# A change to a kernel

A Trainium2 kernel in raw Bass. Each change is traced through the code before it is run; then its result is given, and at the end why.

## The inputs

From the reference program:

~~~python
D_MODEL = 1024
BATCH = 1
SEQ = 256
DEPTH = 2
N_MIXERS = 2
N_POOL_GROUPS = 4
POOL_GROUP = D_MODEL // N_POOL_GROUPS
POOL_WINDOWS = (2, 4, 8, 16)
N_HEADS = 16
QK_NOPE = 64
QK_ROPE = 32
V_HEAD = 64
Q_LORA = D_MODEL // 4
KV_LORA = D_MODEL // 8
ROPE_THETA = 10000.0
D_FF = 11 * D_MODEL // 4
Q_BLOCK = 128
EPS = 1e-6
N_MOD = 9
N_POOL_LAYERS = (DEPTH + 1) // 2
N_MLA_LAYERS = DEPTH // 2
ATTN_SCALE = (QK_NOPE + QK_ROPE) ** -0.5
DEPTH_2 = 1
N_HEADS_A = 8
N_KV_HEADS_A = 2
HEAD_DIM_A = 64
IDX_HEADS = 8
IDX_DIM = 64
TOPK_MAX = 256
CONV_CH = 512
CONV_WIDTH = 31
N_MEM = 256
MEM_HEADS = 4
MEM_HEAD_DIM = 128
N_BRANCHES = 3
N_GROUPS = 4
EXPERTS_PER_GROUP = 8
N_EXPERTS = N_GROUPS * EXPERTS_PER_GROUP
TOP_K_INNER = 2
D_FF_EXPERT = 256
IN_COLS = sum(SPLIT_SIZES)
_drawn_inputs = setup_inputs
def setup_inputs(seed=0):
    out = dict(first_inputs(seed))
    for name, value in second_inputs(seed + 1).items():
        if name != "x":
            out[name + "_2"] = value
    return out
def setup_inputs(seed=0):
    import zlib
    import numpy as np
    out = dict(_drawn_inputs(seed))
    spreads = {}
    factors = {'pool_b': 2.883,
     'mla_q_norm': 4.269,
     'g_mix_2': 3.305,
     'b_gate_2': 8.0,
     'g_qa_2': 8.0,
     'g_ka_2': 8.0,
     'g_idx_k_2': 5.437,
     'conv_b_2': 8.0,
     'ln_g_2': 15.05,
     'ln_b_2': 37.712,
     'g_mem_2': 8.0,
     'g_qm_2': 8.0,
     'g_km_2': 8.0,
     'b_rg_2': 64.0,
     'b_re_2': 58.167,
     'g_ffn_2': 7.681}
    for name, (base, spread) in spreads.items():
        noise = np.random.default_rng([zlib.crc32(name.encode()), seed]).standard_normal(out[name].shape)
        drawn = base * np.exp(spread * noise) if base else spread * noise
        out[name] = __import__('jax').numpy.asarray(drawn.astype(out[name].dtype))
    for name, factor in factors.items():
        out[name] = (out[name] * factor).astype(out[name].dtype)
    return out
~~~

## The kernel

This version passes the check below. Parts that the changes do not touch are left out, as marked.

~~~python
from contextlib import ExitStack
import numpy as np
import concourse.bass as bass
from concourse import mybir
F32 = mybir.dt.float32
F32R = mybir.dt.float32r
ACT = mybir.ActivationFunctionType
ALU = mybir.AluOpType
AX_X = mybir.AxisListType.X
P = 128
T = 2
S = 256
D = 1024
KD = D // P
# ... lines 15 to 26 left out
CONVW = 31
# ... lines 28 to 30 left out
class Queues:
    NAMES = ("tensor", "vector", "scalar", "gpsimd", "sync")
# ... lines 33 to 40 left out
        self.last, self.seen = {}, {}
# ... lines 42 to 44 left out
    def wait(self, waits):
# ... lines 46 to 51 left out
        for w in waits:
            if w.value > self.seen.get(w.sem.name, 0):
# ... lines 54 to 58 left out
    def put(self, name, fn, waits, own=True):
# ... lines 60 to 62 left out
        if own and name in self.last and name != "tensor":
            waits.append(self.last[name])
        value = self.values[name].get(index) if self.values else None
        tok = Tok(name, index, self.sems[name], value)
        self.last[name] = tok
# ... lines 68 to 86 left out
def build(nc, I, out_ap):
    ctx = ExitStack()
    with ctx:
        def sb(name, shape, dt=F32):
            return ctx.enter_context(nc.sbuf_tensor(name, shape, dt))
# ... lines 92 to 96 left out
        Q = Queues({n: sem(f"done_{n}") for n in Queues.NAMES})
        def pe(fn, *w):
            return Q.put("tensor", fn, w)
        def dve(fn, *w, own=True):
            return Q.put("vector", fn, w, own)
        def act(fn, *w, own=True):
            return Q.put("scalar", fn, w, own)
        def pool(fn, *w, own=True):
            return Q.put("gpsimd", fn, w, own)
        PS = ctx.enter_context(nc.psum_tensor("banks", [P, 8, 512], F32))
        PB = [PS[:, i, :] for i in range(8)]
        YB = [[0, 1], [2, 3]]
        AB = [4, 5]
        raw = [sb(f"raw{i}", [P, CHUNK]) for i in range(NRAW)]
        uh = [sb(f"uh{i}", [P, UNIT], F32R) for i in range(NUNIT)]
        ul = [sb(f"ul{i}", [P, UNIT], F32R) for i in range(NUNIT)]
        ident = sb("ident", [P, P])
        x = sb("x", [P, T, D])
        hh = sb("hh", [P, KD, S], F32R)
        hl = sb("hl", [P, KD, S], F32R)
        Gs = sb("Gs", [P, 3, D])
        G = [Gs[:, i, :] for i in range(3)]
        bh = sb("bh", [P, 4, S], F32R)
        bl = sb("bl", [P, 4, S], F32R)
        gT_h = [bh[:, 2 * i:2 * i + 2, :] for i in range(2)]
        gT_l = [bl[:, 2 * i:2 * i + 2, :] for i in range(2)]
        sg = sb("sg", [P, T, 256])
        ug = [sb(f"ug{i}", [P, T, 256]) for i in range(2)]
        full = sb("full", [P, 2, 512])
        ab = sb("ab", [P, 6, 2, KD])
        ngc = sb("ngc", [P, 96])
        cc = sb("cc", [P, 48])
        sc = sb("sc", [P, KD])
        st = sb("st", [P, 280])
        comb = Gs[:, 0, 0:64].rearrange("p (t n) -> p t n", t=T)
# ... lines 132 to 138 stand in the diff
            def arena(*shape):
                n = int(np.prod(shape))
                a = AR[:, at[0]:at[0] + n]
                at[0] += n
                assert at[0] <= ARENA, at[0]
                if len(shape) == 2:
                    a = a.rearrange("p (a b) -> p a b", b=shape[1])
                elif len(shape) == 3:
                    a = a.rearrange("p (a b c) -> p a b c", b=shape[1], c=shape[2])
                return a
            chunks = []
            def plan_rows(key, w, k0, kk, c0, n, conv=True):
                v = w.rearrange("(k p) n -> p k n", p=P)[:, k0:k0 + kk, c0:c0 + n]
                chunks.append((key, [(v, kk, n, 0)], kk, n, conv))
            def plan_block(key, w, c0, n, K=KD):
# ... lines 154 to 163 left out
            def plan_ada(i, j):
                w = I["ada_w"][i]
                for k0 in (0, 4):
                    plan_rows(("ada", i, j), w, k0, 4, j * 512, 512, conv=False)
# ... lines 168 to 222 left out
            def pump():
                while nxt[0] < len(chunks) and (nxt[0] < NRAW or nxt[0] - NRAW in chunk_rel):
                    m = nxt[0]
                    key, pcs, kk, n, conv = chunks[m]
# ... lines 227 to 229 left out
                    for v, k_, n_, c0 in pcs:
                        w = v.shape[-1]
                        base += 16
                        tok = Q.dma("sync", lambda e, d=slot[:, :, c0:c0 + w], v=v: e.dma_start(d, v), waits,
# ... lines 234 to 246 left out
            def convert(u):
                m, h, kk, n = units[u]
# ... lines 249 to 268 left out
            later, rate, spent, after_unit = [], [1.5], [0.0], [lambda: None]
# ... lines 270 to 275 left out
            def flush(mark=None):
                while later and not (mark is not None and mark in done_marks):
                    later.pop(0)[1]()
                spent[0] = 0.0
            done_marks = set()
            def put_off(weight, fn):
                later.append((weight, fn))
            def put_mark(mark):
                later.append((0.0, lambda: done_marks.add(mark)))
            def take_unit(key):
# ... lines 286 to 291 left out
                m, h, kk, n = units[u]
# ... lines 293 to 302 left out
            def take_raw(key):
                m = cpos[0]
                k, pcs, kk, n, conv = chunks[m]
                assert k[:len(key)] == key and not conv, (k, key)
                cpos[0] += 1
                return m, raw[m % NRAW][:, 0:kk * n].rearrange("p (k n) -> p k n", n=n), dma_tok[m]
            def give_raw(m, tok):
                chunk_rel[m] = [tok]
                pump()
            def linear(key, K, lhi, llo, lt, banks, first=True, last=True, mid=None):
                k = 0
                tok = None
                while k < K:
                    u, hi, lo, kk, n, ut = take_unit(key)
# ... lines 317 to 319 left out
                    for t in range(T):
                        for j in range(kk):
                            for c in range((n + 511) // 512):
# ... lines 323 to 327 left out
                                s1 = last and k + j == K - 1
# ... lines 329 to 334 left out
                    k += kk
                    step(rate[0])
                    after_unit[0]()
                ahead(upos[0] - 1)
                return tok
            loads = [0]
            def load(dst, src, *w, q="gpsimd"):
# ... lines 342 to 348 stand in the diff
            l2 = []
            r0 = 0
            where = {}
            for nm, rows in (("c", 8), ("mla_q_norm", 2), ("mla_kv_norm", 1), ("g_mix_2", 8), ("conv_b_2", 4),
                             ("ln_g_2", 4), ("ln_b_2", 4), ("g_mem_2", 8), ("g_ffn_2", 8)):
                l2.append(load(stk2[r0:r0 + rows, :], I[nm].rearrange("a (k p) -> (a k) p", p=P), q="scalar"))
                where[nm] = r0
                r0 += rows
            t_n = load(stk1, I["norm_g"].rearrange("i m (k p) -> (i m k) p", p=P), q="scalar")
            t_x = [load(x[:, t, :], I["x"][0, t * P:(t + 1) * P, :], q="scalar") for t in range(T)]
            def col(nm, k):
                return cc[:, where[nm] + k:where[nm] + k + 1]
            tp = pe(lambda e: e.transpose(PB[7][:, 0:r0], stk2[0:r0, :], ident[0:r0, 0:r0]), t_id, l2)
            t_cc = dve(lambda e: e.tensor_copy(cc[:, 0:r0], PB[7][:, 0:r0]), tp)
            t_sc = act(lambda e: e.activation(sc[:, :], cc[:, 0:8], ACT.Silu), t_cc)
            tp = pe(lambda e: e.transpose(PB[6][:, 0:96], stk1, ident[0:96, 0:96]), t_n)
            t_ng = dve(lambda e: e.tensor_copy(ngc[:, :], PB[6][:, 0:96]), tp)
            free[7] = [t_cc]
            free[6] = [t_ng]
            def bcast_row(src, n):
                return src.to_broadcast([P, n])
            g_tok, g_done = {}, {}
            def load_G(s, *w):
                i, m = s // 3, s % 3
                src = I["norm_g"][i, 2 * m + 1:2 * m + 2, :]
                g_tok[s] = load(G[s % 3][:, :], src.to_broadcast([P, D]), *w)
            load_G(0)
            load_G(1)
            load_G(2, t_ng, t_cc)
            t_ab = load(adab[0:36, :], I["ada_b"].rearrange("i (j n) -> (i j) n", n=512), q="scalar")
# ... lines 379 to 399 stand in the diff
                        gc = ngc[:, i * 48 + (s % 3) * 16 + half * 4:i * 48 + (s % 3) * 16 + half * 4 + 4]
# ... lines 401 to 447 stand in the diff
                tv = dve(lambda e: e.tensor_scalar(v, ss, 1.0 / n, EPS, ALU.mult, ALU.add), w)
                ts = act(lambda e: e.activation(r, v, ACT.Sqrt), tv)
                dve(lambda e: e.reciprocal(r, r), ts)
                dve(lambda e: e.tensor_tensor(a, r, r, ALU.mult))
                dve(lambda e: e.tensor_tensor(a, a, v, ALU.mult))
                dve(lambda e: e.tensor_scalar(a, a, -0.5, 1.5, ALU.mult, ALU.add))
                return dve(lambda e: e.scalar_tensor_tensor(dst, r, weight, a, ALU.mult, ALU.mult))
            def row_squares(dst, src, *w):
                o = full[:, :, :].rearrange("p a b -> p (a b)")
                return act(lambda e: e.activation(o, src, ACT.Square, accum_out=dst), w)
            RB = [6, 7, 4, 5]
            rb = [0]
            def to_T(src, K, dst_h, dst_l, scale=None, bias=None, func=None, keep=None, waits=(), wdst=()):
                toks = []
                for k0 in range(0, K, 2):
                    b = RB[rb[0] % 4]
                    rb[0] += 1
                    nk = min(2, K - k0)
                    for k in range(nk):
                        for t in range(T):
                            tp = pe(lambda e, k=k, t=t, b=b: e.transpose(
                                PB[b][:, k * S + t * P:k * S + (t + 1) * P], src(t, k0 + k), ident[:, :]),
                                waits, free[b], t_id)
                    ps = PB[b][:, 0:nk * S].rearrange("p (k n) -> p k n", n=S)
                    H, L = (dst_h[:, k0:k0 + nk, :], dst_l[:, k0:k0 + nk, :]) if dst_h is not None else (None, None)
                    fl = full[:, (k0 // 2) % 2, 0:nk * S].rearrange("p (k n) -> p k n", n=S)
                    if scale is None:
                        th = act(lambda e: e.activation(H, ps, ACT.Copy), tp, wdst)
                        tl = dve(lambda e: e.tensor_tensor(L, ps, H.bitcast(F32), ALU.subtract), th)
                        fr = [th, tl]
                    elif func is None:
                        if keep is not None:
                            fl = keep[:, k0:k0 + nk, :]
                        for k in range(nk):
                            sc_, bi_ = scale(k0 + k), (bias(k0 + k) if bias is not None else 0.0)
                            tf = dve(lambda e: e.tensor_scalar(fl[:, k, :], ps[:, k, :], sc_, bi_, ALU.mult, ALU.add),
                                     tp, wdst)
                        fr = [tf]
                        if H is None:
                            toks += [[tf]] * nk
                            free[b] = fr
                            continue
                        th = act(lambda e: e.activation(H, fl, ACT.Copy), tf)
                        tl = dve(lambda e: e.tensor_tensor(L, fl, H.bitcast(F32), ALU.subtract), th)
                    else:
                        for k in range(nk):
                            sc_, bi_ = scale(k0 + k), bias(k0 + k)
                            tf = act(lambda e: e.activation(fl[:, k, :], ps[:, k, :], func, bias=bi_, scale=sc_),
                                     tp, wdst)
                        th = act(lambda e: e.activation(H, fl, ACT.Copy))
# ... lines 498 to 502 left out
            def prenorm(waits=(), src=None, dst=None):
                src = x if src is None else src
                dst = xn if dst is None else dst
                for t in range(T):
                    ta = row_squares(st[:, 4 + t:5 + t], src[:, t, :], waits[t:t + 1] if len(waits) == T else waits)
                rstd(st[:, 6:8], st[:, 4:6], D, ta)
                for t in range(T):
                    tk = dve(lambda e: e.tensor_scalar(dst[:, t, :], src[:, t, :], st[:, 6 + t:7 + t], None,
# ... lines 511 to 515 left out
            def pre(s, keep=None, split=True):
                wd = [Q.last["tensor"]]
                flush()
                tk = prenorm(x_tok)
                toks = to_T(rows_xn, KD, hh if split else None, hl, scale=lambda k: ab[:, s, 0, k:k + 1],
                            bias=lambda k: ab[:, s, 1, k:k + 1],
                            keep=keep, waits=[tk], wdst=wd + ab_tok[s])
                last_pe_xn[:] = [Q.last["tensor"]]
                return toks
            def post(s, src, weight, waits, psum=True):
# ... lines 526 to 529 left out
                if psum:
                    t0 = row_squares(st[:, 4:5], src(0), waits)
# ... lines 532 to 534 left out
                else:
                    for t in range(T):
                        t1 = row_squares(st[:, 4 + t:5 + t], src(t), waits)
# ... lines 538 to 554 left out
            def ffn_like(nb, kin, kout, toks, between, combine=None):
                def spread(b):
                    i = b % 2
                    for f in range(2):
                        for t in range(T):
                            tp = pe(lambda e, f=f, t=t: e.transpose(
# ... lines 561 to 579 left out
                for b in range(nb):
                    i = b % 2
                    tok = linear(kin(b), KD, lh, ll, toks, [[AB[0]], [AB[1]]], mid=(lambda b=b: spread(b - 1)) if b else None)
                    for t in range(T):
                        ta = act(lambda e, t=t: e.activation(sg[:, t, :], PB[AB[t]][:, 0:256], ACT.Silu), tok, ff["sg"])
                        if combine is None:
                            td = dve(lambda e, t=t: e.tensor_tensor(ug[i][:, t, :], sg[:, t, :], PB[AB[t]][:, 256:512],
                                                                   ALU.mult), ta, ff["ugfree"][i])
                        else:
                            td = dve(lambda e, t=t: e.scalar_tensor_tensor(
# ... lines 590 to 623 left out
            t_pb = load(pbb, I["pool_b"].rearrange("a g n -> a (g n)").to_broadcast([P, D]))
            t_ps = load(psb, I["pool_scale"].to_broadcast([P, D]))
# ... lines 626 to 629 left out
            t_mem = load(mrow, I["mem_2"][0].rearrange("(t p) n -> p t n", p=P), x_tok)
            pre(1, keep=hp[:, :, 8:264], split=False)
            tk = prenorm([t_mem], mrow, mrow)
            mtoks = to_T(lambda t, k: mrow[:, t, k * P:(k + 1) * P], KD, hh, hl,
                         scale=lambda k: col("g_mem_2", k), waits=[tk], wdst=[Q.last["tensor"]])
            mtr = [Q.last["tensor"]]
            zt = []
            for g in range(4):
                src = hp[:, 2 * g:2 * g + 2, :]
                n = 272
                for m in range(g + 1):
                    sh = 1 << m
                    n -= sh
                    dst = (sA, sB)[m % 2]
                    dve(lambda e, dst=dst, src=src, n=n, sh=sh: e.tensor_tensor(
                        dst[:, :, 0:n], src[:, :, 0:n], src[:, :, sh:sh + n], ALU.add))
                    src = dst
                o = 8 - (1 << g)
                z = zT[:, 2 * g:2 * g + 2, :]
                dve(lambda e, z=z, src=src, o=o, g=g: e.tensor_tensor(
                    z, src[:, :, o:o + S], rc[:, g:g + 1, :].to_broadcast([P, 2, S]), ALU.mult), t_rc, mtr)
                zt.append(dve(lambda e, z=z, g=g: e.tensor_tensor(z, z, hp[:, 2 * g:2 * g + 2, 8:264], ALU.subtract)))
            tok = linear(("kv",), KD, lh, ll, mtoks, [[4], [5]])
            tok2 = linear(("kv",), KD, lh, ll, mtoks, [[0], [2]])
            for t in range(T):
                tk = act(lambda e: e.activation(KM[:, t, :], PB[4 + t], ACT.Copy), tok)
                free[4 + t] = [tk]
# ... lines 657 to 663 stand in the diff
                    b = YB[t][g // 2]
                    for k in range(2):
                        tp = pe(lambda e, g=g, t=t, k=k, b=b: e.matmul(
                            PB[b][:, (g % 2) * 256:(g % 2) * 256 + 256], zT[:, 2 * g + k, t * P:(t + 1) * P],
                            w[:, 2 * g + k, :], start=(k == 0), stop=(k == 1)), zt[g], dt, free[b])
            give_raw(m, tp)
            for t in range(T):
                for h in range(2):
                    b = YB[t][h]
                    o = yp[:, t, h * 512:(h + 1) * 512]
                    td = dve(lambda e, o=o, b=b, h=h: e.tensor_tensor(o, PB[b][:, :], pbb[:, h * 512:(h + 1) * 512],
                                                                     ALU.add), tp, t_pb)
# ... lines 676 to 682 stand in the diff
                x1, x2 = v[:, :, 0:half], v[:, :, half:2 * half]
                c = cos.unsqueeze(1).to_broadcast([P, nh, half])
                s = sin.unsqueeze(1).to_broadcast([P, nh, half])
                a, b = tmp[0], tmp[1]
                a = a[:, 0:nh * half].rearrange("p (h d) -> p h d", d=half)
# ... lines 688 to 693 left out
                return dve(lambda e: e.tensor_tensor(x2, x2, b, ALU.add))
            def attention(nh, hd, vd, qrow, krow, kshare, vrow, orow, scale, tq, bufs, mask=None, extra=None):
# ... lines 696 to 699 left out
                sums = st[:, 64:64 + 2 * nh]
                result = []
                cp = {}
                def zero(h):
                    i = h % 2
                    for t in range(T):
                        pe(lambda e, t=t: e.transpose(PB[6][0:hd, t * P:(t + 1) * P], qrow(h, t), ident[:, :]),
                           tq, free[6])
                    for t in range(T):
                        tp = pe(lambda e, t=t: e.transpose(PB[6][0:hd, S + t * P:S + (t + 1) * P], krow(h // kshare, t),
                                                           ident[:, :]))
                    tc = act(lambda e: e.activation(qk[i][0:hd, :], PB[6][0:hd, :], ACT.Copy), tp, fq[i])
                    free[6] = [tc]
                    cp[h] = tc
                def one(h):
                    i = h % 2
                    b = AB[i]
                    tc = cp[h]
                    for t in range(T):
                        ts = pe(lambda e, t=t: e.matmul(PB[b][:, t * S:(t + 1) * S], qk[i][0:hd, t * P:(t + 1) * P],
                                                        qk[i][0:hd, S:2 * S], start=True, stop=True), tc, free[b])
                    fq[i] = [ts]
                    if mask is not None:
                        sv = sm[i].rearrange("p (t n) -> p t n", n=S)
                        tm = dve(lambda e: e.tensor_tensor(sv, PB[b][:, :].rearrange("p (t n) -> p t n", n=S), mask,
                                                           ALU.add), ts)
                        free[b] = [tm]
                    else:
                        sv = PB[b][:, :].rearrange("p (t n) -> p t n", n=S)
                    m2 = mx[:, 2 * i:2 * i + 2]
                    dve(lambda e: e.tensor_reduce(m2, sv, AX_X, ALU.max), ts)
                    tm = dve(lambda e: e.tensor_scalar(m2, m2, -scale, None, ALU.mult))
                    for t in range(T):
                        te = act(lambda e, t=t: e.activation(pr[i][:, t * S:(t + 1) * S], sv[:, t, :], ACT.Exp,
                                                             bias=m2[:, t:t + 1], scale=scale,
                                                             accum_out=sums[:, 2 * h + t:2 * h + t + 1]), tm, fp[i])
                    if mask is None:
                        free[b] = [te]
                    ex[h] = te
                def two(h):
                    i = h % 2
                    for c in range(2):
                        for t in range(T):
                            tp = pe(lambda e, c=c, t=t: e.transpose(
# ... lines 744 to 806 left out
            for t in range(T):
                td = dve(lambda e, t=t: e.tensor_copy(lat[:, t, :], PB[AB[t]][:, 0:416]), tok)
                free[AB[t]] = [td]
                for c, (a, n) in enumerate(((0, 256), (256, 128))):
                    ts = act(lambda e, t=t, c=c, a=a, n=n: e.activation(
                        full[:, 1, 0:n], lat[:, t, a:a + n], ACT.Square,
                        accum_out=st[:, 10 + 2 * c + t:11 + 2 * c + t]), td)
# ... lines 814 to 819 left out
            for k in range(3):
                b = 6 if k < 2 else 7
                for t in range(T):
                    tp = pe(lambda e, k=k, t=t, b=b: e.transpose(
                        PB[b][:, (k % 2) * S + t * P:(k % 2) * S + (t + 1) * P], lat[:, t, k * P:(k + 1) * P],
                        ident[:, :]), td, free[b])
                dst = cqT[:, k, :] if k < 2 else ckT
# ... lines 827 to 831 left out
            for k in range(2):
                m, w, dt = take_raw(("uq",))
                for t in range(T):
                    for c in range(3):
                        tp = pe(lambda e, k=k, t=t, c=c, w=w: e.matmul(
# ... lines 837 to 851 left out
            for nm, tgt in (("mla_w_uk", 0), ("mla_w_uv", 1)):
                m, w, dt = take_raw((nm,))
                for t in range(T):
                    for c in range(2):
                        b = YB[t][c]
                        tp = pe(lambda e, t=t, c=c, w=w, b=b: e.matmul(
# ... lines 858 to 863 left out
                        else:
                            tk = act(lambda e, t=t, c=c, b=b: e.activation(vr[:, t, c * 512:(c + 1) * 512], PB[b][:, :],
                                                                          ACT.Copy), tp)
                        free[b] = [tk]
                give_raw(m, tp)
            for t in range(T):
                rope(lat[:, t, 384:416].rearrange("p (h d) -> p h d", h=1), T, 1, 16, ropeC[:, 0, t, :], ropeC[:, 1, t, :],
                     tmpA, t_rp)
                dve(lambda e, t=t: e.tensor_copy(krv[:, t, :, 64:96],
                                                 lat[:, t, 384:416].unsqueeze(1).to_broadcast([P, 16, 32])))
                tk2 = rope(qrv[:, t, :, 64:96], T, 16, 16, ropeC[:, 0, t, :], ropeC[:, 1, t, :], tmpA, ta)
            att = attention(16, 96, 64, lambda h, t: qrv[:, t, h, :], lambda h, t: krv[:, t, h, :], 1,
                           lambda c, h: vr[:, c, h * 64:(h + 1) * 64],
                           lambda t: orow_a[:, t, :].rearrange("p (h d) -> p h d", d=64),
                           96 ** -0.5, [tk, tk2], (qk, pr, pT, None, st[:, 96:100]))
            flush()
            wd = [Q.last["tensor"]]
            toks = to_T(lambda t, k: orow_a[:, t, k * P:(k + 1) * P], KD, hh, hl,
                        waits=att, wdst=wd)
            tok = linear(("mo",), KD, lh, ll, toks, YB)
# ... lines 884 to 886 left out
            QK = arena(T, 19, 64)
            V = arena(T, 128)
            QM = arena(T, 4, 128)
            wi = arena(T, 8)
            gqk = arena(3, 64)
            gqm = arena(2, 128)
            rp32 = arena(2, T, 32)
            cw = arena(4, CONVW)
            uT = arena(4, 286)
            mask = arena(T, S)
# ... lines 897 to 903 stand in the diff
            yc = G[0].rearrange("p (k n) -> p k n", n=S)
            ht = G[2]
            qk = [flat2(ug[0][:, :, :]), flat2(ug[1][:, :, :])]
            pT = [ht[:, 0:512], ht[:, 512:1024]]
            KMv = KM.rearrange("p t (h d) -> p t h d", d=P)
            base = list(x_tok)
            tgn = [load(gqk[:, i:i + 1, :], I[nm].unsqueeze(0).to_broadcast([P, 1, 64]), base)
                   for i, nm in enumerate(("g_qa_2", "g_ka_2", "g_idx_k_2"))]
            tgn += [load(gqm[:, i, :], I[nm].to_broadcast([P, 128]), base) for i, nm in enumerate(("g_qm_2", "g_km_2"))]
            t_rp = load(rp32, I["rope32_c"].rearrange("p (a t d) -> p a t d", a=2, t=2), base)
            t_cm = load(mask, I["cap_c"].rearrange("p (t n) -> p t n", n=S), base)
            cwr = om[0:CONVW, 0, :]
            t_bg = load(adab[0:6, :], I["b_gate_2"].rearrange("a (j n) -> (a j) n", n=512), base)
            tk = prenorm(x_tok)
            toks = to_T(rows_xn, KD, hh, hl, scale=lambda k: col("g_mix_2", k), waits=[tk], wdst=[Q.last["tensor"]])
            t_cw = load(cwr, I["conv_w_2"][0].rearrange("j a n -> j (a n)"), Q.last["tensor"])
            tz = dve(lambda e: e.memset(uT[:, :, 0:30], 0.0), base)
            def norm_steps(v, nh, hd, gains, waits):
                ss, rr = st[:, 20:20 + 2 * nh], st[:, 42:42 + 2 * nh]
                def squares(t):
                    tmp = ht[:, 0:nh * hd].rearrange("p (h d) -> p h d", d=hd)
                    dve(lambda e: e.tensor_tensor(tmp, v(t), v(t), ALU.mult), waits)
                    dve(lambda e: e.tensor_reduce(ss[:, t * nh:(t + 1) * nh], tmp, AX_X, ALU.add))
                def scaled(t):
                    dve(lambda e: e.tensor_tensor(v(t), v(t), rr[:, t * nh:(t + 1) * nh].unsqueeze(2)
                                                  .to_broadcast([P, nh, hd]), ALU.mult))
                def gained(t, a, n, g):
                    dve(lambda e: e.tensor_tensor(v(t)[:, a:a + n, :], v(t)[:, a:a + n, :],
                                                  g.to_broadcast([P, n, hd]), ALU.mult), tgn)
                for t in range(T):
                    put_off(nh * hd * 2.1e-3, lambda t=t: squares(t))
                put_off(1.5, lambda: rstd(rr, ss, hd))
# ... lines 936 to 948 left out
            def ix_copy(h):
                i = h % 2
                src = (lambda t: QK[:, t, 10, :]) if h < 0 else (lambda t: QK[:, t, 11 + h, :])
                dst = pr[0][0:64, 0:S] if h < 0 else qk[i][0:64, 0:S]
                for t in range(T):
                    tp = pe(lambda e: e.transpose(PB[6][0:64, t * P:(t + 1) * P], src(t), ident[:, :]),
# ... lines 955 to 957 left out
            def ix_score(h):
# ... lines 959 to 964 left out
                ta = act(lambda e: e.activation(pT[h % 2], PB[b], ACT.Relu, scale=0.125), ts, ix.get(("d", h - 2)),
                         Q.last["vector"] if h < 2 else [])
                free[b] = [ta]
                for t in range(T):
# ... lines 969 to 971 left out
                    else:
                        td = dve(lambda e: e.scalar_tensor_tensor(
                            score[:, t, :], rl[:, t, :], wi[:, t, h:h + 1], score[:, t, :], ALU.mult, ALU.add), ta)
                ix["d", h] = td
            def index_steps():
                put_off(0.0, lambda: ix_copy(-1))
                for h in range(9):
# ... lines 979 to 983 left out
                    put_off(0.8, go)
                put_off(0.6, lambda: dve(lambda e: e.tensor_tensor(score, score, mask, ALU.min), t_cm))
                for r in range(8):
                    for t in range(T):
                        def mark(t=t):
                            m8 = st[:, 260 + 8 * t:268 + 8 * t]
                            dve(lambda e: e.max(m8, score[:, t, :]))
                            dve(lambda e: e.match_replace(score[:, t, :], m8, score[:, t, :], MARK))
                        put_off(0.8, mark)
                def to_mask():
                    dve(lambda e: e.tensor_scalar(score, score, MARK, None, ALU.is_equal))
                    dve(lambda e: e.scalar_tensor_tensor(mask, mask, 0.0, score, ALU.is_gt, ALU.mult))
                    ix["mask"] = dve(lambda e: e.tensor_scalar(mask, mask, -1.0, -NEG, ALU.add, ALU.mult))
# ... lines 997 to 1007 stand in the diff
            fill = []
            def filler(n):
                for _ in range(n):
                    if fill:
                        conv_done[0] = conv_taps(*fill.pop(0))
            conv_done = [None]
# ... lines 1014 to 1018 left out
            def conv_transposes():
                for k in range(4):
                    tp = pe(lambda e: e.transpose(PB[7][:, k * 32:k * 32 + CONVW], cwr[:, k * P:(k + 1) * P],
                                                  ident[0:CONVW, 0:CONVW]), t_cw, free[7])
                tc = dve(lambda e: e.tensor_copy(cw, PB[7][:, 0:128].rearrange("p (k j) -> p k j", j=32)[:, :, 0:CONVW]),
                         tp)
                free[7] = [tc]
                tcw = tc
                for k0 in (0, 2):
                    b = 6 if k0 else 5
                    for k in range(2):
                        for t in range(T):
                            tp = pe(lambda e: e.transpose(
                                PB[b][:, k * S + t * P:k * S + (t + 1) * P], ca[:, t, (k0 + k) * P:(k0 + k + 1) * P],
                                ident[:, :]), t_u, free[b])
                    tc = act(lambda e: e.activation(
# ... lines 1035 to 1049 stand in the diff
                    src = PB[b]
                    if n_ == 0:
                        tk = act(lambda e: e.activation(ca[:, t, :], src, ACT.Copy), tok)
                    elif n_ == 1:
                        tk = act(lambda e: e.activation(full[:, t, :], src, ACT.Sigmoid), tok)
                        t_u = dve(lambda e: e.tensor_tensor(ca[:, t, :], ca[:, t, :], full[:, t, :], ALU.mult), tk)
                    elif n_ == 2:
                        act(lambda e: e.activation(QK[:, t, 10, :], src[:, 0:64], ACT.Copy), tok, base)
                        tk = act(lambda e: e.activation(wi[:, t, :], src[:, 64:72], ACT.Copy, scale=8 ** -0.5), tok)
                    elif n_ == 3:
                        tk = act(lambda e: e.activation(QK[:, t, 11:19, :], f64(src), ACT.Copy), tok)
                    elif n_ == 4:
                        tk = act(lambda e: e.activation(QK[:, t, 0:8, :], f64(src), ACT.Copy), tok)
                    elif n_ == 5:
                        act(lambda e: e.activation(QK[:, t, 8:10, :], f64(src[:, 0:128]), ACT.Copy), tok)
                        tk = act(lambda e: e.activation(V[:, t, :], src[:, 128:256], ACT.Copy), tok)
                    else:
                        tk = act(lambda e: e.activation(QM[:, t, :, :], src.rearrange("p (h d) -> p h d", d=128),
                                                        ACT.Copy), tok)
# ... lines 1069 to 1105 left out
            btoks = to_T(lambda t, k: om[:, t, k * P:(k + 1) * P], 4, bh, bl, waits=ix["att"],
                         wdst=[Q.last["tensor"]])
            norm_steps(lambda t: QM[:, t, :, :], 4, 128, [(0, 4, gqm[:, 0:1, :])], tqm)
            norm_steps(lambda t: KMv[:, t, :, :], 4, 128, [(0, 4, gqm[:, 1:2, :])], base)
            def go_m():
                ix["mem"] = attention(
# ... lines 1112 to 1114 left out
                    128 ** -0.5, [Q.last["vector"]], (qk, pr, pT, None, st[:, 96:100]), extra=lambda: filler(3))
                put_mark("mem")
            put_off(0.0, go_m)
# ... lines 1118 to 1120 left out
            flush("mem")
            def branch(btoks, g, gt):
                tb = linear(("br",), 4, lbh, lbl, btoks, YB)
                tks = []
                for c in range(2):
                    for t in range(T):
                        b = YB[t][c]
                        o = gt(c, t)
                        tk = dve(lambda e: e.tensor_tensor(o, o, PB[b], ALU.mult), tg[g, c], tb)
                        free[b] = [tk]
                        if g != 0:
                            tk = dve(lambda e: e.tensor_tensor(ga[:, c, t, :], ga[:, c, t, :], o, ALU.add))
                        filler(1)
                return tk
            fill_rate[0] = 3
            after_unit[0] = lambda: filler(fill_rate[0])
            branch(btoks, 0, lambda c, t: ga[:, c, t, :])
            btoks = to_T(lambda t, k: om[:, t, k * P:(k + 1) * P], 4, bh, bl, waits=ix["mem"],
                         wdst=[Q.last["tensor"]])
# ... lines 1140 to 1146 stand in the diff
                                                  ident[:, :]), tcv, free[6 + t])
            for t in range(T):
                s6, s2 = st[:, 20 + 8 * t:26 + 8 * t], st[:, 40 + 2 * t:42 + 2 * t]
                dve(lambda e: e.bn_stats(s6, PB[6 + t]), tp)
                dve(lambda e: e.bn_aggr(s2, s6))
                dve(lambda e: e.tensor_copy(st[:, 50 + t:51 + t], s2[:, 1:2]))
            rstd(st[:, 52:54], st[:, 50:52], 1)
            for t in range(T):
                tk = dve(lambda e: e.tensor_scalar(om[:, t, :], PB[6 + t], st[:, 40 + 2 * t:41 + 2 * t],
                                                   st[:, 52 + t:53 + t], ALU.subtract, ALU.mult),
                         Q.last["tensor"])
                free[6 + t] = [tk]
            btoks = to_T(lambda t, k: om[:, t, k * P:(k + 1) * P], 4, bh, bl, scale=lambda k: col("ln_g_2", k),
                         bias=lambda k: col("ln_b_2", k), func=ACT.Silu, waits=[tk], wdst=[Q.last["tensor"], tk])
            tk = branch(btoks, 1, lambda c, t: gc[:, c, t, :])
            toks = to_T(lambda t, k: ga[:, k // 4, t, (k % 4) * P:(k % 4 + 1) * P], KD, hh, hl,
                        waits=[tk], wdst=[Q.last["tensor"]])
            tok = linear(("wo",), KD, lh, ll, toks, YB)
            for t in range(T):
                for h in range(2):
                    xs = x[:, t, h * 512:(h + 1) * 512]
                    tk = dve(lambda e, xs=xs, t=t, h=h: e.tensor_tensor(xs, xs, ypsum(t, h), ALU.add), tok)
# ... lines 1169 to 1171 left out
            hf = arena(KD, S)
            wr = arena(KD, 36)
            rbias = arena(36)
            tw = [load(wr[:, :, 0:4], I["w_rg_2"][0].rearrange("(k p) n -> p k n", p=P), x_tok),
                  load(wr[:, :, 4:36], I["w_re_2"][0].rearrange("(k p) n -> p k n", p=P), x_tok),
                  load(rbias[:, 0:4], I["b_rg_2"].to_broadcast([P, 4]), x_tok),
                  load(rbias[:, 4:36], I["b_re_2"].to_broadcast([P, 32]), x_tok)]
            tie = arena(8)
# ... lines 1180 to 1183 left out
            toks = to_T(rows_xn, KD, hh, hl, scale=lambda k: col("g_ffn_2", k),
                        keep=hf, waits=[tk], wdst=[Q.last["tensor"], tk])
            for t in range(T):
                for k in range(KD):
                    tp = pe(lambda e, t=t, k=k: e.matmul(PB[7][:, t * 64:t * 64 + 36], hf[:, k, t * P:(t + 1) * P],
                                                         wr[:, k, :], start=(k == 0), stop=(k == KD - 1)),
                            toks[k], tw, free[7])
            for t in range(T):
# ... lines 1192 to 1198 left out
                ta = act(lambda e, gl=gl, ngm=ngm, gs=gs, z=z: e.activation(z[:, 8:12], gl, ACT.Exp, bias=ngm, scale=1.0,
                                                                       accum_out=gs), tn)
# ... lines 1201 to 1218 left out
                tn = dve(lambda e, dv=dv, v8=v8: e.tensor_tensor(dv, v8[:, 1:2], v8[:, 0:1], ALU.subtract))
# ... lines 1220 to 1225 left out
                dve(lambda e, o1=o1, o2=o2, w2=w2: e.scalar_tensor_tensor(o1, o2, w2, o1, ALU.mult, ALU.add))
                cv = comb[:, t, :].rearrange("p (g e) -> p g e", e=8)
                tcb = dve(lambda e, cv=cv, o1=o1, oh=oh: e.tensor_tensor(
                    cv, o1.unsqueeze(1).to_broadcast([P, 4, 8]), oh.unsqueeze(2).to_broadcast([P, 4, 8]), ALU.mult))
# ... lines 1230 to 1232 left out
            for t in range(T):
                for h in range(2):
                    xs = x[:, t, h * 512:(h + 1) * 512]
                    tk = dve(lambda e, xs=xs, t=t, h=h: e.tensor_tensor(xs, xs, ypsum(t, h), ALU.add), tok)
                outs.append(load(out_ap[0, t * P:(t + 1) * P, :], x[:, t, :], tk, q="sync"))
            if Q.active in (None, "sync"):
                Q.wait(outs)
            assert cpos[0] == len(chunks), (cpos, len(chunks))
        flow()
        Q.counted()
        block = ctx.enter_context(nc.Block())
        def emit(name):
            def body(eng):
                Q.begin(name, eng)
# ... lines 1247 to 1253 left out
_INS = ["x", "c", "ada_w", "ada_b", "norm_g", "ffn_w_in", "ffn_w_out", "pool_w", "pool_b", "pool_scale",
        "mla_w_in", "mla_q_norm", "mla_kv_norm", "mla_w_uq", "mla_w_uk", "mla_w_uv", "mla_w_o", "mem_2",
        "g_mix_2", "w_in_2", "b_gate_2", "g_qa_2", "g_ka_2", "g_idx_k_2", "conv_w_2", "conv_b_2", "ln_g_2",
        "ln_b_2", "g_mem_2", "w_mem_kv_2", "g_qm_2", "g_km_2", "w_br_a_2", "w_br_b_2", "w_br_m_2", "w_o_2",
        "g_ffn_2", "w_rg_2", "b_rg_2", "w_re_2", "b_re_2", "w_up_2", "w_down_2"]
# ... lines 1259 to 1264 stand in the diff
        n = np.clip(t + w // 2, 0, S) - np.clip(t - w // 2, 0, S)
        rc.append(1.0 / n)
    out["rc_c"] = np.asarray(rc, dtype=f)
    for half, name in ((16, "rope16_c"), (32, "rope32_c")):
        inv = (10000.0 ** (-(np.arange(half, dtype=f) / f(half)))).astype(f)
        ang = (t.astype(f)[:, None] * inv[None, :]).astype(f).astype(np.float64)
        cs = np.stack([np.cos(ang), np.sin(ang)])
        out[name] = np.ascontiguousarray(cs.reshape(2, T, P, half).transpose(2, 0, 1, 3).reshape(P, -1)).astype(f)
    ca = (t[None, :] <= t[:, None]).astype(f)
    ca = np.where(ca > 0, f(3e38), f(NEG))
    out["cap_c"] = np.ascontiguousarray(ca.reshape(T, P, S).transpose(1, 0, 2).reshape(P, -1))
    out["tie_c"] = np.arange(8, 0, -1).astype(f)[None, :]
# ... lines 1277 to 1293 left out
~~~

## The check

Each version is built for the chip and then run in the instruction-level simulator with its race detector on. The run must end, and the outputs must be finite and agree with the reference within bounds. A version can fail by a data race, a semaphore race, a deadlock, NaN or inf, wrong values, a read of memory that it has not written, or a refusal by the build. The simulator fills memory that was never written with NaN and refuses most reads of bytes that still belong to an earlier tile.

## Change 1, to the kernel above

~~~diff
--- before.py
+++ after.py
@@ -132,7 +132,7 @@
         AR = sb("arena", [P, ARENA])
         adab = sb("adab", [P, 512])
         kvm = sb("kvm", [P, 2, T, 512])
-        ones = sb("ones", [P, P])
+        sum4 = sb("sum4", [P, P])
         def flow():
             free = {i: [] for i in range(8)}
             at = [0]
@@ -342,7 +342,7 @@
                 loads[0] += 1
                 s = sem(f"load{loads[0]}")
                 return Q.dma(q, lambda e: e.dma_start(dst, src), w, s, 16)
-            t_ones = dve(lambda e: e.memset(ones[:, :], 1.0))
+            t_s4 = load(sum4[:, :], I["sum4_c"], q="scalar")
             t_id = load(ident[:, :], I["ident_c"], q="scalar")
             stk1 = G[2][0:96, 0:128]
             stk2 = G[2][0:48, 128:256]
@@ -379,21 +379,17 @@
             ab_tok = {s: [] for s in range(6)}
             xn = arena(T, D)
             XN_END = at[0]
-            acc, bz = arena(2, 512), arena(2, 512)
-            dtmp = arena(512)
-            bz_tok, acc_free, n_ada = {}, {}, [0]
-            def clear_bz():
-                return dve(lambda e: e.memset(bz, 0.0), [acc_free[n] for n in acc_free])
-            def ada_end(i, j, tok, dtmp=dtmp):
+            def ada_end(i, j, tok):
                 s, kind, half = i * 3 + j // 6, (j // 2) % 3, j % 2
                 if kind == 2:
                     g = G[s % 3][:, half * 512:half * 512 + 512]
                     tk = dve(lambda e: e.scalar_tensor_tensor(g, PB[7], 1.0, g, ALU.add, ALU.mult), tok, g_tok[s])
                     g_done.setdefault(s, []).append(tk)
                 else:
-                    d = dtmp.rearrange("p (a b) -> p a b", b=P)
+                    d = full[:, 1, :].rearrange("p (a b) -> p a b", b=P)
                     dve(lambda e: e.tensor_tensor(d, PB[7].rearrange("p (a b) -> p a b", b=P),
-                                                  ident[:, :].unsqueeze(1).to_broadcast([P, 4, P]), ALU.mult), tok)
+                                                  ident[:, :].unsqueeze(1).to_broadcast([P, 4, P]), ALU.mult),
+                        tok, Q.last["scalar"])
                     dst = ab[:, s, 1 - kind, half * 4:half * 4 + 4]
                     tk = dve(lambda e: e.tensor_reduce(dst, d, AX_X, ALU.add))
                     if kind == 1:
@@ -401,47 +397,31 @@
                         tk = dve(lambda e: e.scalar_tensor_tensor(dst, dst, 1.0, gc, ALU.add, ALU.mult), t_ng)
                     ab_tok[s].append(tk)
                 free[7] = [tk]
-            def ada_pe(i, j):
-                for q in range(2):
-                    m, w, dt = take_raw(("ada", i, j))
-                    for k in range(4):
-                        kk = q * 4 + k
-                        tok = pe(lambda e: e.matmul(PB[7], sc[:, kk:kk + 1].to_broadcast([P, P]), w[:, k, :],
-                                                    start=(kk == 0), stop=False), dt, t_sc,
-                                 free[7] if kk == 0 else [])
-                    give_raw(m, tok)
+            def ada(i, j):
+                got = [take_raw(("ada", i, j)) for _ in range(2)]
                 r = i * 18 + j
-                tok = pe(lambda e: e.matmul(PB[7], ident[0:36, r:r + 1].to_broadcast([36, P]),
-                                            adab[0:36, :], start=False, stop=True), t_ab, t_id)
-                ada_end(i, j, tok, full[:, 0, :])
-            def ada_dve(i, j):
-                n = n_ada[0]
-                n_ada[0] += 1
-                p = n % 2
-                tb = load(bz[0:1, p, :], I["ada_b"][i:i + 1, j * 512:(j + 1) * 512], t_bz, acc_free.get(n - 2))
-                got = [take_raw(("ada", i, j)) for _ in range(2)]
-                def one(k):
-                    m, w, dt = got[k // 4]
-                    a = acc[:, p, :]
-                    o = bz[:, p, :] if k == 0 else a
-                    tk = dve(lambda e: e.scalar_tensor_tensor(a, w[:, k % 4, :], sc[:, k:k + 1], o, ALU.mult,
-                                                              ALU.add),
-                             dt, t_sc, [tb, acc_mm.get(n - 2)] if k == 0 else [])
-                    if k == 0:
-                        acc_free[n] = tk
-                    if k % 4 == 3:
-                        give_raw(m, tk)
-                    if k == 7:
-                        acc_mm[n] = pe(lambda e: e.matmul(PB[7], ones[:, :], a, start=True, stop=True), tk, free[7])
-                        later.insert(min(3, len(later)), (1.2, lambda: ada_end(i, j, acc_mm[n])))
-                for k in range(8):
-                    put_off(0.6, lambda k=k: one(k))
-            acc_mm = {}
-            t_bz = clear_bz()
-            def ada(i, j):
-                ada_dve(i, j)
+                def parts():
+                    pe(lambda e: e.matmul(PB[7][0:32, :], ident[0:36, r:r + 1].to_broadcast([36, 32]),
+                                          adab[0:36, :], start=True, stop=False), t_ab, t_id, free[7])
+                    for k in range(KD):
+                        m, w, dt = got[k // 4]
+                        g = (k + 1) % 4
+                        tok = pe(lambda e: e.matmul(
+                            PB[7][32 * g:32 * g + 32, :], sc[:, k:k + 1].to_broadcast([P, 32]), w[:, k % 4, :],
+                            start=(k < 3), stop=(k >= 4)), dt, t_sc)
+                        if k % 4 == 3:
+                            give_raw(m, tok)
+                    ada_s[i, j] = act(lambda e: e.activation(full[:, 0, :], PB[7], ACT.Copy), tok,
+                                      Q.last["vector"])
+                def total():
+                    tok = pe(lambda e: e.matmul(PB[7], sum4[:, :], full[:, 0, :], start=True, stop=True),
+                             ada_s[i, j], t_s4)
+                    ada_end(i, j, tok)
+                parts()
+                put_off(1.3, total)
+            ada_s = {}
             def warm():
-                act(lambda e: e.activation(st[:, 258:259], ones[:, 0:1], ACT.Sqrt), t_ones)
+                act(lambda e: e.activation(st[:, 258:259], sum4[:, 0:1], ACT.Sqrt), t_s4)
             def rstd(dst, ss, n, *w, weight=1.0):
                 c = ss.shape[-1]
                 v, r, a = st[:, 128:128 + c], st[:, 160:160 + c], st[:, 192:192 + c]
@@ -657,7 +637,8 @@
                 tk = act(lambda e: e.activation(VM[:, t, :], PB[2 * t], ACT.Copy), tok2)
                 free[2 * t] = [tk]
             for a in ada_pool:
-                ada_pe(*a)
+                ada(*a)
+                flush()
             m, w, dt = take_raw(("pw",))
             for g in range(4):
                 for t in range(T):
@@ -676,7 +657,6 @@
                     free[b] = [td]
                     tk = dve(lambda e, o=o, h=h: e.tensor_tensor(o, o, psb[:, h * 512:(h + 1) * 512], ALU.mult), t_ps)
             post(1, lambda t: yp[:, t, :], 1.0, [tk], psum=False)
-            t_bz = clear_bz()
             ffn(0, 1)
             ffn(1, 0)
             def rope(v, n_t, nh, half, cos, sin, tmp, *w, dve=dve):
@@ -897,7 +877,6 @@
             score = arena(T, S)
             pr = [flat2(sg[:, :, :]), arena(512)]
             ga = arena(2, T, 512)
-            ptmp = arena(S)
             om = xf[:, 0:1024].rearrange("p (t n) -> p t n", t=T)
             ca = xf[:, 1024:2048].rearrange("p (t n) -> p t n", t=T)
             gm = [G[1].rearrange("p (t n) -> p t n", t=T), ca]
@@ -997,11 +976,6 @@
                 put_off(1.4, to_mask)
             def conv_taps(k, j):
                 y, u, w = yc[:, k, :], uT[:, k, j:j + S], cw[:, k, j:j + 1]
-                if k >= 2:
-                    if j == 0:
-                        return pool(lambda e: e.tensor_scalar(y, u, w, col("conv_b_2", k), ALU.mult, ALU.add), t_uT)
-                    pool(lambda e: e.tensor_scalar(ptmp, u, w, None, ALU.mult))
-                    return pool(lambda e: e.tensor_tensor(y, y, ptmp, ALU.add))
                 if j == 0:
                     return dve(lambda e: e.tensor_scalar(y, u, w, col("conv_b_2", k), ALU.mult, ALU.add), t_uT)
                 return dve(lambda e: e.scalar_tensor_tensor(y, u, w, y, ALU.mult, ALU.add))
@@ -1035,15 +1009,12 @@
                         uT[:, k0:k0 + 2, 30:286], PB[b].rearrange("p (k n) -> p k n", n=S), ACT.Copy), tp, tz)
                     free[b] = [tc]
                 return [tc, tcw]
-            t_uT, pool_last, fill_rate = [], [None], [0]
+            t_uT, fill_rate = [], [0]
             for n_, (c0, n) in enumerate(PROJ):
                 b0, b1 = pairs[n_ % 2]
                 def go_conv():
                     t_uT.append(conv_transposes())
-                    fill[:] = [(k, j) for j in range(CONVW) for k in (0, 1)]
-                    for j in range(CONVW):
-                        for k in (2, 3):
-                            pool_last[0] = conv_taps(k, j)
+                    fill[:] = [(k, j) for j in range(CONVW) for k in range(4)]
                 mid = go_conv if n_ == 3 else None
                 tok = linear(("pj",), KD, lh, ll, toks, [[b0], [b1]], mid=mid)
                 for t, b in ((0, b0), (1, b1)):
@@ -1140,7 +1111,7 @@
             branch(btoks, 2, lambda c, t: gm[c][:, t, :])
             filler(999)
             fill_rate[0] = 0
-            tcv = [conv_done[0], Q.last["vector"], pool_last[0]]
+            tcv = [conv_done[0], Q.last["vector"]]
             for k0 in range(4):
                 for t in range(T):
                     tp = pe(lambda e: e.transpose(PB[6 + t][:, k0 * P:(k0 + 1) * P], yc[:, k0, t * P:(t + 1) * P],
@@ -1259,6 +1230,7 @@
 def _constants():
     f = np.float32
     out = {"ident_c": np.eye(P, dtype=f)}
+    out["sum4_c"] = np.tile((np.arange(P) % 32 == 0).astype(f)[:, None], (1, P))
     t = np.arange(S)
     rc = []
     for w in (2, 4, 8, 16):
~~~

### Trace

1. Hunks, in order.
- `ones` becomes `sum4` [128,128], the same size. Its memset becomes a scalar-queue load of `sum4_c`.
- `acc`, `bz`, `dtmp` and `clear_bz` leave the arena. `ada_end` uses `full[:, 1, :]` with an added wait on `Q.last["scalar"]`.
- `ada_pe` and `ada_dve` become one `ada`: nine matmuls into the quadrants of bank 7, an ACT copy to `full[:, 0, :]`, and a put-off `total` matmul with `sum4`.
- `warm` reads `sum4`. The `ada_pool` loop gains `flush()`. One `clear_bz` call goes.
- `ptmp` goes and the conv taps for k=2,3 move from GpSimd to DVE. `fill` holds 4*31 = 124 entries and `tcv` loses `pool_last`.
- `_constants` gains `sum4_c`.

2. `sum4`: `t_s4 = load(sum4[:, :], I["sum4_c"], q="scalar")`. The array is `np.tile(..., (1, P))` of a [128,1] column, so [128,128] fp32, with ones at rows 0, 32, 64 and 96. `total` waits `t_s4` and so does `warm`. The code that turns `_constants` into inputs is left out; `ident_c` travels the same dictionary. Every printed use of `ones` is replaced.

3. Do the accumulation flags fit the bank? The bias matmul writes `PB[7][0:32, :]` with start=True. The group is g=(k+1)%4:
- k=0: g=1, start.
- k=1: g=2, start.
- k=2: g=3, start.
- k=3: g=0, no start, so it adds onto the bias.
- k=4..7: g=1,2,3,0, no start, stop=True.

PSUM's page in the Trainium skill gives the clear as bank by written quadrant, so the start at g=1 leaves quadrant 0's bits alone. Each quadrant has one start and then adds. All 128 partitions are written before ACT reads them.

4. Operand legality. `sc[:, k:k+1].to_broadcast([P, 32])` gives K=128, M=32; `w[:, k % 4, :]` gives N=512, one bank. The outputs start at 0, 32, 64 and 96, which the TensorE page of the Trainium skill lists as column tile positions. All operands start at row 0, so no two different row tiles write the bank. `ident[0:36, r:r+1]` has r = i*18+j, at most 35, and picks row r of `adab`, as before.

5. Values. Every partition of a quadrant holds the same partial sum. `sum4` picks one row from each, so `total` gives bias + sum over all eight k, on all 128 output partitions. `ada_end` then reads what it read before: a broadcast row for kind 2, and the ident-masked diagonal otherwise.

6. Raw slots: `got` takes both chunks in the old order. `give_raw` follows k=3 and k=7 with the PE token of the last reader. For k=3, the matmuls 0 to 3 complete in program order, so the token covers them. The DMA refill is safe.

7. Ordering inside one `ada`. The first matmul waits `free[7]`. The ACT copy waits `tok` (k=7) and `Q.last["vector"]`, so earlier DVE readers of `full[:, 0, :]` are done. `total` waits `ada_s[i, j]`, so bank 7 is not overwritten while ACT reads it. `ada_end` waits `tok` and sets `free[7]`. The DVE product into `full[:, 1, :]` waits the last scalar token, which covers an earlier `row_squares` write.

8. Can two calls overlap? `parts` runs at once, `total` is put off, and `free[7]` is not set by the ACT copy. Two calls with no `total` between them would let the second `parts` write bank 7 under the first copy and overwrite `full[:, 0, :]`. The printed call site reads `ada(*a)` then `flush()`: first, middle and last trips each drain `later`. Other call sites, in the ffn path and before the first `pre`, lie in lines left out. In a `linear`, `step(rate[0])` drains entries after each unit, so a call per block would have its `total` issued in between. This stays open for the unseen sites.

9. Can `full` be overwritten while a `total` is pending or running? `pre` does `flush()` before `prenorm`, so a pending value is consumed in issue order. `row_squares(..., w)` then writes all of `full` on ACT waiting only `x_tok` and the last scalar token. If that flush really issued a `total`, its PE read and the DVE product on `full[:, 1, :]` would be unordered with ACT. It matters only if `later` still holds one there. In the pool section, `flush()` ends each trip, the `yp` adds on DVE follow, and the next user of `full` is the `row_squares` in `post`. `post(1, ..., [tk], psum=False)` waits the last DVE token, which comes after every `ada_end` on that in-order queue, and `ada_end` waited on the PE read. That closes here. For the ffn tails, the opening of `post` is left out.

10. Bank 7 after the pool loop: the next printed users are `to_T` and the latent transposes, both waiting `free[b]`, which `ada_end` has set to its last DVE reader before the first of them. Banks 0 to 3 for `pw` are untouched by `ada`.

11. Latent squares: ACT writes `full[:, 1, 0:n]` waiting `td`, a DVE copy issued just before. Any earlier `ada_end` on DVE precedes `td`, so its reduce has read the product. A pending copy sits in `full[:, 0, :]`, which this does not touch.

12. Removed waits: the `bz` tokens and `acc_free` go together with their buffers. No printed line still names `acc`, `bz`, `dtmp`, `t_bz` or `ada_pe`. The arena only shrinks.

13. Conv. `fill` iterates j outer, k inner, so each k starts at j=0, which initialises `y`, and runs to j=30. The first taps on each path wait `t_uT`, including the `cw` token. `filler` pops in order and `filler(999)` drains what is left of the 124 entries. `conv_done[0]` and `Q.last["vector"]` cover every `yc` write now that no tap is on GpSimd. `ptmp` and `pool_last` have no printed reader left. `to_T` uses `full` for the later Silu after `tcv`, with no `ada` pending.

14. Weighing. Arithmetic, flags, tile positions, the conv move and the constant hold. The riskiest new access is the ACT write of `full[:, 0, :]` held until a deferred `total`. On printed lines it is closed by `Q.last["vector"]`, the `ada_s` wait and the `flush()` calls. Should it fail, a race on `full` or bank 7 at an unseen call site is likeliest. The printed lines forecast a pass, with that reserve.

Verdict before the run: it passes the check (chance of passing: 64 in 100).

### Result

The version failed with a data race.

~~~text
RaceCondition: Single-core race (core 0)
READ(full) without proper synchronization with prior op WRITE(full) which is Activation instruction #21, but this READ is only synchronized with Activation instructions through #20.
Prior Instruction I-12809 : ACT Activation wait:S[done_scalar]>=5 out=[dt.float32@full_set:[[1024, 128], [1, 1024]], dt.float32@st_set+4:[[280, 128], [1, 1]]] in=[dt.float32@x_set:[[2048, 128], [1, 1024]], 0, 1, 0] func=ActivationFunctionType.Square  update:S[done_scalar]++1
Current Instruction I-123 :  PE Matmult wait:S[done_scalar]>=5 out=[dt.float32@banks_set+3584:[[4096, 128], [1, 512]]] in=[dt.float32@full_set:[[1024, 128], [1, 512]], dt.float32@sum4_set:[[128, 128], [1, 128]]] start_tensor_calc=True stop_tensor_calc=True tile_size=(128, 128) tile_position=(0, 0)  update:S[done_tensor]++1
~~~

## Trying a fix

Step 9 found it: the Square writing all of `full` and `st_set+4` is the first `row_squares` of `prenorm`. It waits `done_scalar` 5, as does the `total` matmul reading `full[:, 0, :]` beside `sum4`; nothing orders that write after the read. Unseen callers could repeat it, so `row_squares` and `ada` settle pending totals.

~~~diff
--- before.py
+++ after.py
@@ -418,7 +418,12 @@
                              ada_s[i, j], t_s4)
                     ada_end(i, j, tok)
+                settle()
                 parts()
-                put_off(1.3, total)
-            ada_s = {}
+                ada_due.append(total)
+                put_off(1.3, settle)
+            ada_s, ada_due = {}, []
+            def settle():
+                while ada_due:
+                    ada_due.pop(0)()
             def warm():
                 act(lambda e: e.activation(st[:, 258:259], sum4[:, 0:1], ACT.Sqrt), t_s4)
@@ -435,5 +440,6 @@
             def row_squares(dst, src, *w):
                 o = full[:, :, :].rearrange("p a b -> p (a b)")
-                return act(lambda e: e.activation(o, src, ACT.Square, accum_out=dst), w)
+                settle()
+                return act(lambda e: e.activation(o, src, ACT.Square, accum_out=dst), w, Q.last["vector"])
             RB = [6, 7, 4, 5]
             rb = [0]
~~~

Every `total` is followed by `ada_end` on DVE, whose operations wait for that matmul. The new wait on `Q.last["vector"]` therefore orders Square after the PE read and after the product in `full[:, 1, :]`. `settle` keeps a pending copy from being overwritten by a square or another `ada`. The added waits name earlier work, so they form no cycle. An unseen user of `full` or bank 7 between copy and total remains the main risk. Chance of passing: 77 in 100.

The patched version passed the check.

The run confirms that the check no longer finds the race; the patched version was not run on a chip. `Q.last["vector"]` cures the fault, but makes every `row_squares` wait for the latest DVE work, more order than needed. Both `settle()` calls guard against left-out callers and were not tested alone. `to_T` also writes `full` without settling; in `pre`, `flush()` precedes it.

## Why change 1 failed

A wait on the copy orders what comes after the copy, not the next ACT write against the PE read: both are released together. The rule comes from the Trainium skill's architecture overview: engines run independently, and unsynchronized access to the same memory is a real hazard. A chip could therefore feed squares of `x` into the modulation sum (not run). Before the change, `ada_dve` had PE read `acc` and DVE use `dtmp`, both arena buffers apart from `full`.

The trace in hindsight. Step 9 held the fault and dropped it. It had first said the pending value is "consumed in issue order", which orders nothing between PE and ACT. It then made the hazard conditional on `later` still holding an entry, though a `total` issued earlier and not yet complete is as unordered, and closed it on the pool section, where `post` waits on a DVE token. The printed `pre` itself flushes immediately before `prenorm`, and its `to_T` waits for `ab_tok[s]`, which `ada_end` fills, so a `total` issued there had to be reckoned with; the `ada` calls before the first `pre` are in left-out lines.

The same gap covered `full[:, 1, :]`: the Square could overwrite the product while DVE reduces it. The patched version orders this through `Q.last["vector"]`. Step 14 repeated the error: `Q.last["vector"]` and `ada_s` protect the copy and the read after it, while `flush()` only issues instructions. None of them holds back the next ACT write. Steps 3, 4 and 13 agree with the printed code.

To carry over. When a change moves a deferred matmul's operand into a shared scratch buffer, list every later writer of that buffer on another engine and find its wait on the reader's token or a later PE token, direct or through work that waited for it. Flushing the deferred call before the writer fixes only issue order, not completion.
